# A change to a kernel

A Trainium2 kernel in raw Bass. Each change is traced through the code before it is run; then its result is given, and at the end why.

## The inputs

From the reference program:

~~~python
D_MODEL = 1024
BATCH = 1
SEQ = 512
DEPTH = 1
HEAD_DIM = 64
ROPE_THETA = 10000.0
EPS = 1e-6
ATTN_SCALE = HEAD_DIM ** -0.5
Q_BLOCK = 128
DSA_HEADS = 8
DSA_Q_RANK = 256
DSA_KV_RANK = 128
IDX_HEADS = 8
IDX_DIM = 64
IDX_SCALE = IDX_HEADS ** -0.5 * IDX_DIM ** -0.5
DSA_TOPK_MAX = 256
NSA_HEADS = 8
NSA_KV_HEADS = 2
NSA_GROUP = NSA_HEADS // NSA_KV_HEADS
CMP_BLOCK = 32
CMP_STRIDE = 16
SLC_BLOCK = 64
SLC_COUNT = 16
WINDOW = 512
FORCE_BONUS = 1e4
MIX_WIDTH = DSA_HEADS * HEAD_DIM + NSA_HEADS * HEAD_DIM
IN_SIZES = (DSA_Q_RANK, DSA_KV_RANK, IDX_DIM, IDX_HEADS,
            NSA_HEADS * HEAD_DIM, 3 * 2 * NSA_KV_HEADS * HEAD_DIM, NSA_HEADS * 3)
IN_WIDTH = sum(IN_SIZES)
MEM_LEN = 256
XATTN_HEADS = 4
XATTN_HEAD_DIM = 128
D_FF = 4 * D_MODEL
GRID_W = 64
CTX_LEN = 256
N_ADA = 6
HG_HEADS = 8
HG_DK = 128
HG_DV = 128
HG_CHUNK = 64
CONV_CH = 1024
CONV_K = 31
ATT_HEADS = 8
ATT_KV_HEADS = 4
ATT_GROUP = ATT_HEADS // ATT_KV_HEADS
HEAD_DIM_2 = 128
PEER_HEADS = 8
def setup_inputs(seed=0):
    out = dict(first_inputs(seed))
    for name, value in second_inputs(seed + 1).items():
        if name != "x":
            out[name + "_2"] = value
    return out
def setup_inputs(seed=0):
    import zlib
    import numpy as np
    out = dict(_drawn_inputs(seed))
    spreads = {}
    factors = {'dsa_ckv_g': 4.19,
     'dsa_qn_g': 6.202,
     'dsa_kn_g': 6.979,
     'nsa_qn_g': 6.222,
     'nsa_kn_g': 5.336,
     'norm2_g': 7.792,
     'mem_norm_g': 5.128,
     'xq_norm_g': 7.234,
     'xk_norm_g': 7.205,
     'norm3_g': 4.834,
     'conv_b_2': 60.778,
     'conv_ln_g_2': 19.187,
     'conv_ln_b_2': 19.49,
     'att_qn_g_2': 11.268}
    for name, (base, spread) in spreads.items():
        noise = np.random.default_rng([zlib.crc32(name.encode()), seed]).standard_normal(out[name].shape)
        drawn = base * np.exp(spread * noise) if base else spread * noise
        out[name] = __import__('jax').numpy.asarray(drawn.astype(out[name].dtype))
    for name, factor in factors.items():
        out[name] = (out[name] * factor).astype(out[name].dtype)
    return out
~~~

## The kernel

This version passes the check below. Parts that the changes do not touch are left out, as marked.

~~~python
from contextlib import ExitStack
import numpy as np
import concourse.bass as bass
from concourse import mybir
F32 = mybir.dt.float32
U32 = mybir.dt.uint32
U8 = mybir.dt.uint8
ALU = mybir.AluOpType
ACT = mybir.ActivationFunctionType
AX = mybir.AxisListType.X
EPS = 1e-6
NEG = -1.0e30
# ... lines 13 to 29 left out
class Panel:
    pass
def build(nc, d, out):
    ctx = ExitStack()
    with ctx:
# ... lines 35 to 37 left out
        A = ctx.enter_context(nc.sbuf_tensor("arena", [128, NF], F32))
        LM = ctx.enter_context(nc.sbuf_tensor("lmask", [128, 15 * 128], U8))
        PS = ctx.enter_context(nc.psum_tensor("ps", [128, 8, 512], F32))
        ENG = ("pe", "act", "dve", "pool")
        es = {e: sem("s_" + e) for e in ENG}
        cnt = {e: 0 for e in ENG}
        q = {e: [] for e in ENG + ("sp",)}
        pend = {e: [] for e in ENG}
# ... lines 46 to 77 left out
        def now(*ens):
            return [(es[e], cnt[e]) for e in (ens or ENG) if cnt[e]]
        def barrier():
            for e in ENG:
                pend[e] = pend[e] + [t for o, t in zip(ENG, [(es[o], cnt[o]) for o in ENG]) if t[1] and (o != e or e == "pe")]
# ... lines 83 to 88 stand in the diff
            def run(e):
                for w, v in ts:
                    e.wait_ge(w, v)
                e.dma_start(dst, src).then_inc(s, 16)
            q[en].append(run)
            return (s, 16)
        def panel(src, n):
            i = len(panels)
# ... lines 97 to 103 stand in the diff
                    w, v = panels[i - NSLOT].done
# ... lines 105 to 110 stand in the diff
            o = top[0]
            top[0] += n
            assert top[0] <= NF, top[0]
            return A[:, o:o + n]
        RING = take(NSLOT * 4096)
        X = take(4096).rearrange("p (i n) -> p i n", i=4)
        HTf = take(4096)
        HT = HTf.rearrange("p (k n) -> p k n", k=8)
        CTf = take(2048)
        CT = CTf.rearrange("p (k n) -> p k n", k=8)
# ... lines 121 to 123 left out
        SC = take(16).rearrange("p (k r) -> p k r", r=2)
        MODf = take(32)
        MOD = MODf.rearrange("p (f r) -> p f r", r=2)
        BASE = top[0]
        def cs(n):
            o, w = CST[n]
            return CS[:, o:o + w]
        def pr(n, i=0, w=None):
            o, ww = PAR[n]
            return PR[:, o + i:o + (ww if w is None else i + w)]
        ID = cs("id")
        def bc(ap, n):
            return ap.unsqueeze(2).broadcast_to([ap.shape[0], ap.shape[1], n])
        def rep(ap, n):
            return ap.unsqueeze(1).broadcast_to([ap.shape[0], n, ap.shape[1]])
        free = [None] * 8
        turn = {}
        def bank(*which):
            which = which or tuple(range(8))
            k = turn.get(which, 0)
            turn[which] = k + 1
            return which[k % len(which)]
        def mm(ps, lhsT, rhs, *after, start=True, stop=True, inc=None):
            return op("pe", lambda e: e.matmul(ps, lhsT, rhs, start=start, stop=stop), *after,
                      inc=stop if inc is None else inc)
        def tp(ps, src, *after, inc=False):
            return op("pe", lambda e: e.transpose(ps, src, ID[0:src.shape[0], 0:src.shape[0]]), *after, inc=inc)
        def act(o, i, f, *after, **kw):
            return op("act", lambda e: e.activation(o, i, f, **kw), *after)
        def ts(o, i, s1, s2, o0, o1, *after, en="dve"):
            if o1 is None:
                return op(en, lambda e: e.tensor_scalar(o, i, s1, None, o0), *after)
            return op(en, lambda e: e.tensor_scalar(o, i, s1, s2, o0, o1), *after)
        def tt(o, a, b, f, *after, en="dve"):
            return op(en, lambda e: e.tensor_tensor(o, a, b, f), *after)
        def stt(o, a, s, b, f0, f1, *after):
            return op("dve", lambda e: e.scalar_tensor_tensor(out=o, in0=a, scalar=s, in1=b, op0=f0, op1=f1), *after)
        def red(o, i, f, *after, **kw):
            return op("dve", lambda e: e.tensor_reduce(o, i, AX, f, **kw), *after)
        def cp(en, o, i, *after):
            if en == "act":
                return act(o, i, ACT.Copy, *after)
            return op(en, lambda e: e.tensor_copy(o, i), *after)
# ... lines 167 to 172 left out
        def rstd(o, ss, n, *after):
            t = ts(o, ss, 1.0 / n, EPS, ALU.mult, ALU.add, *after)
            w = o.shape[-1]
            return op("pool", lambda e: e.tensor_tensor(o, o, MH[0:o.shape[0], 0:w], ALU.pow), t)
        def norm_t(src, nt, g, dst, xn, st, *after):
            for i in range(nt):
                t = act(xn[:, i, :], src[:, i, :], ACT.Square, *after, accum_out=st[:, i:i + 1])
            t = rstd(st[:, 4:4 + nt], st[:, 0:nt], 1024, t)
            for i in range(nt):
                t = ts(xn[:, i, :], src[:, i, :], st[:, 4 + i:5 + i], None, ALU.mult, None, t)
            return trans(xn, nt, dst, t, g=g)
# ... lines 184 to 196 left out
        def mm_tok(hT, nk, w, n, nt, evac, *after, banks=(), p=None, i0=0):
            for i in range(nt):
                b = bank(*banks)
                for k in range(nk):
                    t = mm(PS[:, b, 0:n], hT[:, k, (i0 + i) * 128:(i0 + i + 1) * 128], w[:, k, :], after, free[b],
                           start=k == 0, stop=k == nk - 1)
                free[b] = evac(i, PS[:, b, 0:n], t)
            return t
# ... lines 205 to 211 left out
            return t
# ... lines 213 to 229 stand in the diff
                x = sb[j % len(sb)][:, 0:u["S"]]
                z["x"], z["r"] = x, r
                if u["mask"] is not None:
# ... lines 233 to 235 left out
                    src = x
                else:
                    t = red(r[:, 0:1], z["ps"], ALU.max, z["s"], sbr[j % len(sb)])
                    src = z["ps"]
# ... lines 240 to 255 left out
            def pv(j):
                u, z = units[j], st[j]
                b = bank(6, 7)
                dv = u["v"][0].shape[-1]
                for a, v in enumerate(u["v"]):
                    t = mm(PS[:, b, 0:dv], z["p"][:, a * 128:(a + 1) * 128], v, z["t"], free[b], start=a == 0,
                           stop=a == len(u["v"]) - 1)
                ptr[j % len(pt)] = t
# ... lines 264 to 278 stand in the diff
            return p.ap.rearrange("p (k n) -> p k n", k=k)
        def heads(ap, w):
            return ap.rearrange("p (h d) -> p h d", d=w)
        top[0] = BASE
        PJf = take(7040)
        PJ = PJf.rearrange("p (i n) -> p i n", i=4)
        Tf = take(9216)
        T = Tf.rearrange("p (h t) -> p h t", h=18)
# ... lines 287 to 300 stand in the diff
        l_lat = load(LAT, d["w_lat"])
        ROWD = nc.dram_tensor("ada_rows", (8, 512), F32, kind="Internal").ap()
        s_row = [sem("s_row0"), sem("s_row1")]
        def ada_steps():
# ... lines 305 to 307 left out
            for c in range(12):
# ... lines 309 to 322 left out
                else:
                    def put(e, c=c, o=o, t2=t2):
                        e.wait_ge(*t2)
                        e.dma_start(ROWD[c - 4:c - 3, :], o[0:1, :]).then_inc(s_row[c % 2], 16)
                    q["act"].append(put)
                yield
        ada = ada_steps()
        def drain(g, n):
            for _ in range(n):
                if next(g, 0) == 0:
                    return
# ... lines 334 to 337 left out
        for c in range(4):
# ... lines 339 to 344 stand in the diff
        KC = take(64).rearrange("p (g n) -> p g n", g=2)
        BV = take(512).rearrange("p (g n) -> p g n", g=2)
        GT = take(96).rearrange("p (i n) -> p i n", i=4)
        WI = take(32).rearrange("p (i n) -> p i n", i=4)
# ... lines 349 to 354 left out
        CK = HTf[:, 1024:1536].rearrange("p (k n) -> p k n", k=1)
# ... lines 356 to 379 left out
        t_q = trans(PJ[:, :, 256:384], 4, CK, t_c, g=pr("ckv"), nk=1)
# ... lines 381 to 409 left out
        t_n = latent_rstd(0, latent(0))
        for i in range(4):
            RI, t = RIS[i % 2], t_n
# ... lines 413 to 419 stand in the diff
            tt(V, V, bc(r30, 64), ALU.mult)
# ... lines 421 to 440 left out
        barrier()
# ... lines 442 to 444 left out
        top[0] = U1
        KB = take(1024).rearrange("p (l n) -> p l n", l=32)
# ... lines 447 to 451 left out
        for src, dst, pe in ((KT, KB, pr("pe", 0, 32)), (VT, VB1, pr("pe", 32, 32))):
            zero(dst[:, :, 31:32])
            tt(dst[:, 0:16, 0:31], src[:, 0:496].rearrange("p (n l) -> p l n", l=16), bc(pe[:, 0:16], 31), ALU.add, t_kv)
# ... lines 455 to 460 stand in the diff
            t_k = mm(PS[0:32, b, 0:128], KB[:, l, :], pk.ap[:, l * 128:(l + 1) * 128], pk.tok, t, free[b], start=l == 0, stop=l == 31)
        pk.done = t_k
        free[b] = cp("act", KCT[0:32, :], PS[0:32, b, 0:128], t_k)
        pv_ = panel(d["w_cmp"][1], 4096)
        b = bank()
        for l in range(32):
# ... lines 467 to 472 stand in the diff
                t = cp("dve", BV[32 * r:32 * r + 32, g, 64 * r:64 * r + 64], PS[32 * r:32 * r + 32, b, 64 * g:64 * g + 64], t_v)
        free[b] = t
# ... lines 475 to 488 left out
        for g in range(2):
            b = bank()
            t1 = tp(PS[:, b, 0:32], KC2[0:32, 128 * g:128 * g + 128], t, free[b], inc=True)
            free[b] = cp("act", KC[:, g, :], PS[:, b, 0:32], t1)
# ... lines 493 to 534 stand in the diff
                for _ in range(16):
# ... lines 536 to 552 stand in the diff
            t_p = act(SC_, SC_, ACT.Exp, t, scale=SCALE)
# ... lines 554 to 564 left out
            yield
# ... lines 566 to 638 stand in the diff
            return now("dve")
        def to(buf):
# ... lines 641 to 670 stand in the diff
                return ts(OX[:, qt, 128 * h:128 * h + 128], ps, ri, None, ALU.mult, None, t)
            return f
        softmax_units([dict(q=QXT[:, h, 128 * qt:128 * qt + 128], k=KXT[:, h, :], S=256, mask=None, scale=128 ** -0.5, ev="act",
                            v=[VX[:, a, 128 * h:128 * h + 128] for a in range(2)], out=o_x(qt, h))
                       for qt in range(4) for h in range(4)], SB, PT, RW)
# ... lines 676 to 692 stand in the diff
                t = act(o, ps, ACT.Relu, t)
# ... lines 694 to 696 left out
        for c in range(8):
# ... lines 698 to 706 stand in the diff
                    for k in range(8):
                        t = mm(PS[:, b, :], AT[:, 8 * kk + k, 128 * i:128 * i + 128], w[:, k, :], p.tok, t_a, free[b],
                               start=kk == 0 and k == 0, stop=kk == 3 and k == 7, inc=k == 7)
# ... lines 710 to 716 stand in the diff
        def spill(e):
            for s, v in n_x:
                e.wait_ge(s, v)
            e.dma_start(XS, X.rearrange("p i n -> p (i n)")).then_inc(s_spill, 16)
# ... lines 721 to 738 stand in the diff
        OT = X.rearrange("p i n -> p (i n)").rearrange("p (k n) -> p k n", k=8)
        LNT = -87.33654475055310898
        ASIDE = [12, 13, 10, 11] + list(range(18, 24))
        NA = len(ASIDE)
        GD = nc.dram_tensor("aside", (NA, 128, 2048), F32, kind="Internal").ap()
        s_gd = [sem(f"s_gd{j}") for j in range(NA)]
# ... lines 745 to 768 left out
        aside = aside_units()
        CVD = nc.dram_tensor("conv", (128, 4096), F32, kind="Internal").ap()
        s_cv = [sem(f"s_cv{k}") for k in range(8)]
        late = []
        def taps(o):
# ... lines 774 to 785 left out
            for k in range(8):
# ... lines 787 to 801 left out
                (late if k > 4 else q["pool"]).append(put)
# ... lines 803 to 812 stand in the diff
            TFo = top[0]
            TF = take(2048)
            KDT = [take(512) for _ in range(2)]
            STt = take(4096).rearrange("p (d h c v) -> p d h c v", d=2, h=4, c=4)
            EL = take(64)
            Z = top[0]
            assert Z + 5184 <= NF - 1024, (Z + 5184, NF)
            KFc, KBc, BFc, BBc = [take(1024) for _ in range(4)]
            Vc = take(1024).rearrange("p (i n) -> p i n", i=2)
            top[0] = Z
            PTf = take(1024)
# ... lines 824 to 847 stand in the diff
            p.done = mm_feat(HT, 8, w3(p, 8), 4, 512, e_q, p.tok)
            for j, kk, zz, kkc, zzc in ((2, KF, BF, KFc, BFc), (4, KBk, BB, KBc, BBc)):
# ... lines 850 to 902 stand in the diff
                    rk[h % 2] = t
                    for a, c in enumerate(order):
                        ps = PS[:, b, 128 * c:128 * c + 128]
                        e1 = el[:, nc_ * h + c:nc_ * h + c + 1]
# ... lines 907 to 912 left out
# ... lines 913 to 924 stand in the diff
            for hp in range(2):
# ... lines 926 to 975 left out
                for dr, kk, bb_ in ((0, kf2, bf2), (1, kb2, bb2)):
                    for w in (64, 32, 16, 8, 4, 2, 1):
                        W = WL[lv % 4]
# ... lines 979 to 990 left out
                W = WL[0]
# ... lines 992 to 1009 left out
            barrier()
# ... lines 1011 to 1019 left out
# ... lines 1020 to 1026 stand in the diff
        W1 = top[0]
# ... lines 1028 to 1034 left out
        ST = take(64)
# ... lines 1036 to 1038 left out
        def merge(br, src, wname, sg, hook=None, dep=None):
# ... lines 1040 to 1102 left out
        def more_norm():
            drain(norm, 1)
        for j, buf in ((16, KA), (17, VA)):
# ... lines 1106 to 1108 left out
        drain(norm, 10 ** 6)
# ... lines 1110 to 1138 left out
        def more_prep():
            q_made.append(1)
            drain(prep, 1)
# ... lines 1142 to 1144 left out
        merge(1, CV, "w_cv", (SGf, OTf[:, 0:2048]), lambda: drain(prep, 4), ts_[-1])
        drain(prep, 10 ** 6)
        barrier()
# ... lines 1148 to 1150 left out
        barrier()
        SB = [QAf[:, 768 * j:768 * j + 768] for j in range(3)]
        PT = [KAf[:, 768 * j:768 * j + 768] for j in range(2)]
# ... lines 1154 to 1162 left out
        barrier()
        top[0] = W1
# ... lines 1165 to 1172 left out
        ST = take(64)
# ... lines 1174 to 1177 left out
        barrier()
# ... lines 1179 to 1184 left out
        barrier()
# ... lines 1186 to 1189 left out
        def layer_norm(x, tmp, g, b, st, o=None):
# ... lines 1191 to 1198 left out
        po = [panel(d["w_o2"][c], 4096) for c in range(2)]
# ... lines 1200 to 1220 left out
        barrier()
        top[0] = W2 + 256
# ... lines 1223 to 1228 left out
        def query(c):
            def e_p(a, ps, t):
                r = cp("act", qp(4 * c + a), ps, t)
                if c:
                    drain(chosen, 8)
# ... lines 1234 to 1324 left out
        def gather(tab, i, j):
# ... lines 1326 to 1331 left out
            op("pool", lambda e: e.indirect_dma_start(GB[k], None, tab, bass.IndirectOffsetOnAxis(ap=idx, axis=0))
               .then_inc(s_gb[k], 16), gb_free[k], t_sel[i, j // 16], inc=False)
# ... lines 1334 to 1337 left out
        def weigh(i, j0):
            c = slice(j0, j0 + BL)
            x, w, y = DOT[i % 2][:, c], WG[i % 2][:, c], T3[:, 0:BL]
            tt(y, x, x, ALU.mult)
            ts(y, y, 0.044715, 1.0, ALU.mult, ALU.add)
            t = tt(y, y, x, ALU.mult)
            t = act(y, y, ACT.Sigmoid, t, scale=2.0 * 0.7978845608028654)
            tt(w, x, GS[i][:, c], ALU.mult, now("pe"))
            return tt(w, w, y, ALU.mult, t)
# ... lines 1347 to 1395 left out
        for (tab, i, j), (k, t) in ahead(seq):
# ... lines 1397 to 1400 left out
            else:
                t1 = add_row(i, j, k, t, t_w[i, j // BL])
                if j == 127:
                    drain(finish(i, t1), 10 ** 6)
# ... lines 1405 to 1450 left out
    cm = np.zeros((128, 512), f)
# ... lines 1452 to 1528 left out
~~~

## The check

Each version is built for the chip and then run in the instruction-level simulator with its race detector on. The run must end, and the outputs must be finite and agree with the reference within bounds. A version can fail by a data race, a semaphore race, a deadlock, NaN or inf, wrong values, a read of memory that it has not written, or a refusal by the build. The simulator fills memory that was never written with NaN and refuses most reads of bytes that still belong to an earlier tile. The race detector takes semaphore waits and drains, with what follows from them, as order. Queue order serves between TensorE's matmuls and transposes, except in the row-tile case below; on another engine it does not order a compute instruction's write after an earlier compute instruction's read, whatever the distance. It also counts as data races, when nothing orders them, two engines on one PSUM bank and 32-partition quadrant, reads included; two matmuls from different row tiles of one tiling mode into one bank and quadrant; and two Pool instructions in which different Q7 cores both read or both write the same 16 partitions, the cores being counted from each operand's start partition. A wait on an engine's compute instruction covers its earlier compute instructions. Most reads of SBUF or PSUM bytes last written under another tensor's name are refused, padding included.

## Change 1, to the kernel above

~~~diff
--- before.py
+++ after.py
@@ -83,6 +83,7 @@
         NSLOT = 3
         slot_sem = [sem(f"s_w{i}") for i in range(NSLOT)]
         panels = []
+        loads = [0] * NSLOT
         def load(dst, src, *after, en="sp"):
             s = sem(f"s_l{len(q[en])}{en}")
             ts = list(flat(after))
@@ -97,7 +98,8 @@
             p = Panel()
             p.done = None
             p.ap = RING[:, (i % NSLOT) * 4096:(i % NSLOT) * 4096 + n]
-            p.tok = (slot_sem[i % NSLOT], 16 * (i // NSLOT + 1))
+            loads[i % NSLOT] += 1
+            p.tok = (slot_sem[i % NSLOT], 16 * loads[i % NSLOT])
             panels.append(p)
             def run(e):
                 if i >= NSLOT:
@@ -105,6 +107,14 @@
                     e.wait_ge(w, v)
                 e.dma_start(p.ap, src).then_inc(slot_sem[i % NSLOT], 16)
             q["sp"].append(run)
+            return p
+        def scratch():
+            i = len(panels)
+            p = Panel()
+            p.done = None
+            p.ap = RING[:, (i % NSLOT) * 4096:(i % NSLOT) * 4096 + 4096]
+            p.tok = panels[i - NSLOT].done
+            panels.append(p)
             return p
         top = [0]
         def take(n):
@@ -213,17 +223,18 @@
         def softmax_units(units, sb, pt, rows, hook=None):
             n = len(units)
             st = [dict() for _ in range(n)]
+            deep = all(u["S"] <= 512 for u in units)
             ptr = [None] * len(pt)
             sbr = [None] * len(sb)
             def qk(j):
                 u, z = units[j], st[j]
-                b = 2 * (j % 2)
+                b = j % 4 if deep else 2 * (j % 2)
                 z["b"] = b
                 S = u["S"]
                 for c in range(0, S, 512):
                     w = min(512, S - c)
                     z["s"] = mm(PS[:, b + c // 512, 0:w], u["q"], u["k"][:, c:c + w], u.get("dep"), free[b])
-                z["ps"] = PS[:, b:b + 2, :].rearrange("p a n -> p (a n)")[:, 0:S]
+                z["ps"] = PS[:, b:b + 1 + (not deep), :].rearrange("p a n -> p (a n)")[:, 0:S]
             def sm(j):
                 u, z = units[j], st[j]
                 r = rows[j % 4]
@@ -264,15 +275,16 @@
                 r = z["r"]
                 op("dve", lambda e: e.reciprocal(r[:, 3:4], r[:, 2:3]), z["e"])
                 free[b] = u["out"](PS[:, b, 0:dv], r[:, 3:4], t)
-            for j in range(n + 2):
+            lag = 2 if deep else 1
+            for j in range(n + lag + 1):
                 if j < n:
                     qk(j)
-                if 0 <= j - 1 < n:
-                    tr(j - 1)
+                if 0 <= j - lag < n:
+                    tr(j - lag)
                 if j < n:
                     sm(j)
-                if 0 <= j - 2 < n:
-                    pv(j - 2)
+                if 0 <= j - lag - 1 < n:
+                    pv(j - lag - 1)
                 if hook:
                     hook(j)
         def w3(p, k):
@@ -287,14 +299,16 @@
         U0 = top[0]
         XN = take(4096).rearrange("p (i n) -> p i n", i=4)
         ST = take(64)
-        l_x = load(X, d["x"].rearrange("a (i p) n -> p (a i) n", p=128))
+        l_x = [load(X[:, i, :], d["x"][0, 128 * i:128 * i + 128, :]) for i in range(4)]
         l_p = load(PR, d["par"])
         l_c = load(CS, d["cst"])
-        LMF = take(1920)
-        l_m = load(LMF, d["lm"])
         zero(MH, en="pool", v=-0.5)
-        cp("pool", LM[:, :], LMF, l_m)
-        t_h = norm_t(X, 4, pr("n1"), HT, XN, ST, l_x, l_c, l_p)
+        for i in range(4):
+            t = act(XN[:, i, :], X[:, i, :], ACT.Square, l_x[i], accum_out=ST[:, i:i + 1])
+        t = rstd(ST[:, 4:8], ST[:, 0:4], 1024, t)
+        for i in range(4):
+            t = ts(XN[:, i, :], X[:, i, :], ST[:, 4 + i:5 + i], None, ALU.mult, None, t)
+        t_h = trans(XN, 4, HT, t, l_c, l_p, g=pr("n1"))
         top[0] = U0 + 7232
         LAT = take(2176)
         RB = take(1024)
@@ -339,6 +353,9 @@
             n = 512 if c < 3 else 224
             p = panel(d["w_in"][c] if c < 3 else d["w_in_b"], 8 * n)
             p.done = mm_tok(HT, 8, w3(p, 8), n, 4, to_proj(512 * c, n), p.tok, t_h)
+        top[0] = U0 + 4160
+        LMF = take(1920)
+        cp("pool", LM[:, :], LMF, load(LMF, d["lm"]))
         barrier()
         top[0] = U0
         VD = take(256).rearrange("p (i n) -> p i n", i=4)
@@ -413,7 +430,8 @@
             if i < 3:
                 t_n = latent_rstd(i + 1, latent(i + 1))
             V = heads(RI, 64)
-            drain(ada, 4)
+            if i < 3:
+                drain(ada, 4)
             r30 = SS[:, 64 + 32 * (i % 2):94 + 32 * (i % 2)]
             zero(r30[:, 8:16], t, v=1.0)
             zero(r30[:, 25:26], v=1.0)
@@ -455,6 +473,7 @@
             t = tt(dst[:, 16:32, 0:31], src[:, 16:512].rearrange("p (n l) -> p l n", l=16), bc(pe[:, 16:32], 31), ALU.add)
         for r in range(4):
             t = cp("dve", VB[:, :, r, :], VB1)
+        drain(ada, 1)
         pk = panel(d["w_cmp"][0], 4096)
         b = bank()
         for l in range(32):
@@ -467,6 +486,7 @@
             t_v = mm(PS[:, b, 0:128], VB[:, l, :, :].rearrange("p r n -> p (r n)"), pv_.ap[:, l * 128:(l + 1) * 128], pv_.tok, t, free[b],
                      start=l == 0, stop=l == 31)
         pv_.done = t_v
+        drain(ada, 10)
         zero(BV)
         for g in range(2):
             for r in range(4):
@@ -493,42 +513,98 @@
         barrier()
         MEf = CTf
         l_me = load(MEf.rearrange("p (i n) -> p i n", i=2), d["mem"].rearrange("a (i p) n -> p (a i) n", p=128), now(), [(r, 64) for r in s_row], en="pool")
+        def head_norm_steps(x, nh, w, g, sq, st):
+            v = heads(x, w)
+            tt(sq, x, x, ALU.mult)
+            yield
+            red(st[:, 0:nh], heads(sq, w), ALU.add)
+            t = rstd(st[:, 32:32 + nh], st[:, 0:nh], w)
+            yield
+            tt(v, v, bc(st[:, 32:32 + nh], w), ALU.mult, t)
+            yield
+            tt(v, v, rep(g, nh), ALU.mult)
+            yield
+        def memory_steps():
+            sc = scratch()
+            MT = sc.ap[:, 0:2048].rearrange("p (k n) -> p k n", k=8)
+            KXf, SQ = sc.ap[:, 2048:3072], sc.ap[:, 3072:4096]
+            KX = KXf.rearrange("p (i n) -> p i n", i=2)
+            ME = MEf.rearrange("p (i n) -> p i n", i=2)
+            for i in range(2):
+                t = act(SQ, ME[:, i, :], ACT.Square, l_me, sc.tok, accum_out=STM[:, i:i + 1])
+                yield
+            t = rstd(STM[:, 4:6], STM[:, 0:2], 1024, t)
+            yield
+            for i in range(2):
+                t = ts(ME[:, i, :], ME[:, i, :], STM[:, 4 + i:5 + i], None, ALU.mult, None, t)
+                yield
+            for k in range(8):
+                b = bank(6, 7)
+                for i in range(2):
+                    t1 = tp(PS[:, b, 128 * i:128 * i + 128], ME[:, i, 128 * k:128 * k + 128], t, free[b], inc=i == 1)
+                free[b] = act(MT[:, k, :], PS[:, b, 0:256], ACT.Copy, t1, scale=pr("nm")[:, k:k + 1])
+                yield
+            t = now("act")
+            for n, buf in (("w_xk", KX), ("w_xv", VX)):
+                p = panel(d[n][0], 4096)
+                for i in range(2):
+                    p.done = mm_tok(MT, 8, w3(p, 8), 512, 1, lambda _, ps, t: cp("act", buf[:, i, :], ps, t), p.tok, t,
+                                    banks=(6, 7), i0=i)
+                    yield
+            pend["dve"] = pend["dve"] + now("act")
+            yield from head_norm_steps(KXf, 8, 128, pr("xkn"), SQ, STM)
+            t = now("dve")
+            for h in range(4):
+                b = bank(6, 7)
+                for i in range(2):
+                    sc.done = tp(PS[:, b, 128 * i:128 * i + 128], KX[:, i, 128 * h:128 * h + 128], t, free[b], inc=i == 1)
+                free[b] = cp("act", KXT[:, h, :], PS[:, b, 0:256], sc.done)
+                yield
+        for e in ENG:
+            pend[e] = pend[e] + [(r, 64) for r in s_row]
         top[0] = U1
         ID_S = take(512)
-        RL = [take(512) for _ in range(2)]
+        RL = [take(512) for _ in range(3)]
         M8 = take(8)
         MKS = [take(512) for _ in range(2)]
-        SB = [take(512) for _ in range(3)]
-        PT = [take(512) for _ in range(2)]
+        SB = [take(512) for _ in range(4)]
+        PT = [take(512) for _ in range(3)]
         RW = [take(8) for _ in range(4)]
         O = [take(1024) for _ in range(2)]
         SC_ = take(256)
         PC = take(256).rearrange("p (g n) -> p g n", g=2)
         SM = take(32)
+        STM = take(64)
+        KXT = CTf[:, 0:1024].rearrange("p (h n) -> p h n", h=4)
+        VX = CTf[:, 1024:2048].rearrange("p (i n) -> p i n", i=2)
         OT = HT
         SCALE = 64 ** -0.5
+        ORDER = (0, 1, 2, 3)
+        at = {qt: n for n, qt in enumerate(ORDER)}
         def before(qt):
             S = (qt + 1) * 128
             qs = slice(qt * 128, qt * 128 + 128)
             cm = cs("cm")[:, (3 - qt) * 128:512]
             if qt:
-                rl_r = [None, None]
+                rl_r = [None] * 3
                 todo = []
                 def weigh(h, r, t):
                     if h == 0:
-                        rl_r[0] = ts(ID_S[:, 0:S], r, WI[:, qt, 0:1], None, ALU.mult, None, t)
+                        rl_r[h % 3] = ts(ID_S[:, 0:S], r, WI[:, qt, 0:1], None, ALU.mult, None, t)
                     else:
-                        rl_r[h % 2] = stt(ID_S[:, 0:S], r, WI[:, qt, h:h + 1], ID_S[:, 0:S], ALU.mult, ALU.add, t)
+                        rl_r[h % 3] = stt(ID_S[:, 0:S], r, WI[:, qt, h:h + 1], ID_S[:, 0:S], ALU.mult, ALU.add, t)
                 for h in range(8):
                     hs = slice(64 * (h % 2), 64 * (h % 2) + 64)
                     b = bank(6, 7)
                     t = mm(PS[:, b, 0:S], T[hs, 4 + h // 2, qs], T[hs, 13, 0:S], free[b])
-                    r = RL[h % 2][:, 0:S]
-                    t = free[b] = act(r, PS[:, b, 0:S], ACT.Relu, t, rl_r[h % 2])
+                    r = RL[h % 3][:, 0:S]
+                    t = free[b] = act(r, PS[:, b, 0:S], ACT.Relu, t, rl_r[h % 3])
                     todo.append((h, r, t))
                     yield
-                    if h:
+                    if h > 1:
                         weigh(*todo.pop(0))
+                yield
+                weigh(*todo.pop(0))
                 weigh(*todo.pop(0))
                 wk = ID_S[:, 0:S]
                 tt(wk, wk, cm, ALU.add)
@@ -536,17 +612,20 @@
                     yield
                     op("dve", lambda e, wk=wk: e.max(M8, wk))
                     op("dve", lambda e, wk=wk: e.match_replace(wk, M8, wk, -3.0e38))
-                ts(MKS[qt % 2][:, 0:S], wk, -2.0e38, NEG, ALU.is_ge, ALU.mult)
-            o = O[qt % 2]
+                ts(MKS[at[qt] % 2][:, 0:S], wk, -2.0e38, NEG, ALU.is_ge, ALU.mult)
+            o = O[at[qt] % 2]
             sc4 = SC_.rearrange("p (j r n) -> p j r n", j=4, r=2)
             mc = rep(cs("mc")[:, 32 * qt:32 * qt + 32], 4)
+            made = []
             for r in range(2):
                 b = bank(6, 7)
                 hs = slice(64 * r, 64 * r + 64)
                 for j in range(4):
                     t = mm(PS[:, b, 32 * j:32 * j + 32], T[hs, 8 + j, qs], KC[hs, j // 2, :], free[b], inc=j == 3)
-                yield
+                made.append((b, t))
+            for r, (b, t) in enumerate(made):
                 free[b] = tt(sc4[:, :, r, :], PS[:, b, 0:128].rearrange("p (j n) -> p j n", j=4), mc, ALU.add, t)
+            yield
             s3 = heads(SC_, 32)
             red(SM[:, 0:8], s3, ALU.max)
             t = tt(s3, s3, bc(SM[:, 0:8], 32), ALU.subtract)
@@ -566,73 +645,90 @@
             b = bank(6, 7)
             for g in range(2):
                 t1 = mm(PS[:, b, 256 * g:256 * g + 256], PC[:, g, :], BV[:, g, :], t, free[b])
-            free[b] = tt(heads(o[:, 512:1024], 64), heads(PS[:, b, :], 64), bc(SM[:, 16:24], 64), ALU.mult, t1, o_read[qt % 2])
+            free[b] = tt(heads(o[:, 512:1024], 64), heads(PS[:, b, :], 64), bc(SM[:, 16:24], 64), ALU.mult, t1, o_read[at[qt] % 2])
+            yield
             yield
         def after(qt):
-            o = O[qt % 2]
+            o = O[at[qt] % 2]
             t_o = now("dve")
             for k in range(0, 8, 4):
                 b = bank(6, 7)
                 for a in range(4):
                     t = tp(PS[:, b, a * 128:(a + 1) * 128], o[:, (k + a) * 128:(k + a + 1) * 128], free[b], t_o, inc=a == 3)
-                o_read[qt % 2] = t
+                o_read[at[qt] % 2] = t
                 free[b] = cp("act", OT[:, k:k + 4, qt * 128:qt * 128 + 128], PS[:, b, :].rearrange("p (a n) -> p a n", n=128), t)
         def o_dsa(qt, h):
             def f(ps, ri, t):
-                return ts(O[qt % 2][:, 64 * h:64 * h + 64], ps, ri, None, ALU.mult, None, t, o_read[qt % 2])
+                return ts(O[at[qt] % 2][:, 64 * h:64 * h + 64], ps, ri, None, ALU.mult, None, t, o_read[at[qt] % 2])
             return f
         def o_nsa(qt, h, br):
-            oo = O[qt % 2][:, 512 + 64 * h:576 + 64 * h]
+            oo = O[at[qt] % 2][:, 512 + 64 * h:576 + 64 * h]
             def f(ps, ri, t):
                 tt(SM[:, 24:25], ri, GT[:, qt, 3 * h + br:3 * h + br + 1], ALU.mult, t)
                 return stt(oo, ps, SM[:, 24:25], oo, ALU.mult, ALU.add)
             return f
         units = []
-        for qt in range(4):
+        for qt in ORDER:
             S = (qt + 1) * 128
             qs = slice(qt * 128, qt * 128 + 128)
             cm = cs("cm")[:, (3 - qt) * 128:512]
             for h in range(8):
                 hs = slice(64 * (h % 2), 64 * (h % 2) + 64)
                 g = h // 4
-                units.append(dict(q=T[hs, h // 2, qs], k=T[hs, 12, :], S=S, mask=MKS[qt % 2][:, 0:S] if qt else cm, scale=SCALE,
+                units.append(dict(q=T[hs, h // 2, qs], k=T[hs, 12, :], S=S, mask=MKS[at[qt] % 2][:, 0:S] if qt else cm, scale=SCALE,
                                   ev="act", v=[VD[:, a, :] for a in range(qt + 1)], out=o_dsa(qt, h)))
                 for br, kk, vv in ((1, 14, 1352), (2, 16, 1608)):
                     units.append(dict(q=T[hs, 8 + h // 2, qs], k=T[hs, kk + g, :], S=S, mask=cm, scale=SCALE, ev="act",
                                       v=[PJ[:, a, vv + 64 * g:vv + 64 * g + 64] for a in range(qt + 1)], out=o_nsa(qt, h, br)))
         o_read = [None, None]
-        drain(before(0), 100)
-        coming = [before(qt) for qt in (1, 2, 3)]
+        drain(before(ORDER[0]), 100)
+        coming = [before(qt) for qt in ORDER[1:]]
         def hook(j):
-            qt, r = divmod(j, 24)
-            if r == 2 and qt:
-                after(qt - 1)
-            if qt < 3:
-                drain(coming[qt], 1 + r % 3 // 2 if r < 23 else 100)
+            n, r = divmod(j, 24)
+            if r == 3 and n:
+                after(ORDER[n - 1])
+            if j >= 44:
+                drain(memory, 1)
+            if n < 3:
+                drain(coming[n], 1 + r % 3 // 2 if r < 23 else 100)
+        memory = memory_steps()
         softmax_units(units, SB, PT, RW, hook)
+        drain(memory, 100)
         barrier()
-        after(3)
+        after(ORDER[3])
         barrier()
         def add_x(c):
             def f(i, ps, t):
                 x = X[:, i, c * 512:(c + 1) * 512]
                 return tt(x, x, ps, ALU.add, t)
             return f
-        for c in range(2):
-            p = panel(d["w_out"][c], 4096)
-            p.done = mm_tok(OT, 8, w3(p, 8), 512, 4, add_x(c), p.tok)
+        def proj_norm(src, nk, ws, g, dst, *after):
+            t_n = [None] * 4
+            def turn(i):
+                for k in (0, 4):
+                    b = bank()
+                    for a in range(4):
+                        t = tp(PS[:, b, a * 128:(a + 1) * 128], XN[:, i, (k + a) * 128:(k + a + 1) * 128], t_n[i], free[b],
+                               inc=a == 3)
+                    free[b] = tt(dst[:, k:k + 4, 128 * i:128 * i + 128], PS[:, b, :].rearrange("p (a n) -> p a n", n=128),
+                                 bc(g[:, k:k + 4], 128), ALU.mult, t)
+            for i in range(4):
+                for c in range(2):
+                    p, w = ws[c]
+                    p.done = mm_tok(src, nk, w, 512, 1, lambda _, ps, t: add_x(c)(i, ps, t), p.tok, after, i0=i)
+                t = act(XN[:, i, :], X[:, i, :], ACT.Square, now("dve"), accum_out=ST[:, i:i + 1])
+                t = rstd(ST[:, 4 + i:5 + i], ST[:, i:i + 1], 1024, t)
+                if i:
+                    turn(i - 1)
+                t_n[i] = ts(XN[:, i, :], X[:, i, :], ST[:, 4 + i:5 + i], None, ALU.mult, None, t)
+            turn(3)
+            return now("dve")
+        top[0] = BASE
+        XN = take(4096).rearrange("p (i n) -> p i n", i=4)
+        ST = take(64)
+        po = [panel(d["w_out"][c], 4096) for c in range(2)]
+        t_h = proj_norm(OT, 8, [(p, w3(p, 8)) for p in po], pr("n2"), HT)
         barrier()
-        def head_norm_steps(x, nh, w, g, sq, st):
-            v = heads(x, w)
-            tt(sq, x, x, ALU.mult)
-            yield
-            red(st[:, 0:nh], heads(sq, w), ALU.add)
-            t = rstd(st[:, 32:32 + nh], st[:, 0:nh], w)
-            yield
-            tt(v, v, bc(st[:, 32:32 + nh], w), ALU.mult, t)
-            yield
-            tt(v, v, rep(g, nh), ALU.mult)
-            yield
         def head_norm(*a):
             for _ in head_norm_steps(*a):
                 pass
@@ -641,30 +737,27 @@
             def f(i, ps, t):
                 return cp(ev(), buf[:, i, :], ps, t)
             return f
-        top[0] = BASE
-        ME = MEf.rearrange("p (i n) -> p i n", i=2)
-        XN = take(4096).rearrange("p (i n) -> p i n", i=4)
-        ST = take(64)
-        KXf, VXf, KXTf, QXf, QXTf, OXf, OXTf, SQ = [take(n) for n in (1024, 1024, 1024, 2048, 2048, 2048, 2048, 2048)]
-        KX, VX, QX, OX = [a.rearrange("p (i n) -> p i n", n=512) for a in (KXf, VXf, QXf, OXf)]
-        KXT, QXT, OXT = [a.rearrange("p (h n) -> p h n", h=4) for a in (KXTf, QXTf, OXTf)]
-        SB = [take(256) for _ in range(3)]
-        PT = [take(256) for _ in range(2)]
+        QXf, QXTf, OXf, OXTf, SQ = [take(2048) for _ in range(5)]
+        QX, OX = [a.rearrange("p (i n) -> p i n", n=512) for a in (QXf, OXf)]
+        QXT, OXT = [a.rearrange("p (h n) -> p h n", h=4) for a in (QXTf, OXTf)]
+        SB = [take(256) for _ in range(4)]
+        PT = [take(256) for _ in range(3)]
         RW = [take(8) for _ in range(4)]
-        t_h = norm_t(ME, 2, pr("nm"), CT, XN, ST, l_me)
-        for nm, buf in (("w_xk", KX), ("w_xv", VX)):
-            p = panel(d[nm][0], 4096)
-            p.done = mm_tok(CT, 8, w3(p, 8), 512, 2, to(buf), p.tok, t_h)
-        barrier()
-        t = head_norm(KXf, 8, 128, pr("xkn"), SQ[:, 0:1024], ST)
-        trans(KX, 2, KXT, t, nk=4)
-        barrier()
-        t_h = norm_t(X, 4, pr("n2"), HT, XN, ST)
+        t_q = [None] * 4
+        def turn_q(i):
+            b = bank()
+            for h in range(4):
+                t = tp(PS[:, b, 128 * h:128 * h + 128], QX[:, i, 128 * h:128 * h + 128], t_q[i], free[b], inc=h == 3)
+            free[b] = cp("act", QXT[:, :, 128 * i:128 * i + 128], PS[:, b, :].rearrange("p (a n) -> p a n", n=128), t)
         p = panel(d["w_xq"][0], 4096)
-        p.done = mm_tok(HT, 8, w3(p, 8), 512, 4, to(QX), p.tok, t_h)
-        barrier()
-        t = head_norm(QXf, 16, 128, pr("xqn"), SQ, ST)
-        trans(QX, 4, QXT, t, nk=4)
+        for i in range(4):
+            p.done = mm_tok(HT, 8, w3(p, 8), 512, 1, lambda _, ps, t: cp("act", QX[:, i, :], ps, t), p.tok, t_h, i0=i)
+            pend["dve"] = pend["dve"] + now("act")
+            drain(head_norm_steps(QX[:, i, :], 4, 128, pr("xqn"), SQ[:, 0:512], ST), 10)
+            if i:
+                turn_q(i - 1)
+            t_q[i] = now("dve")
+        turn_q(3)
         barrier()
         def o_x(qt, h):
             def f(ps, ri, t):
@@ -676,17 +769,13 @@
         barrier()
         t_h = trans(OX, 4, OXT, nk=4)
         p = panel(d["w_xo"], 4096)
-        for c in range(2):
-            p.done = mm_tok(OXT, 4, w3(p, 4)[:, :, 512 * c:512 * c + 512], 512, 4, add_x(c), p.tok, t_h)
+        t_h = proj_norm(OXT, 4, [(p, w3(p, 4)[:, :, 512 * c:512 * c + 512]) for c in range(2)], pr("n3"), HT, t_h)
         barrier()
-        top[0] = BASE
-        XN = take(4096).rearrange("p (i n) -> p i n", i=4)
-        ST = take(64)
+        top[0] = BASE + 4160
         CXf = A[:, NF - 2048:NF]
         CX = CXf.rearrange("p (i n) -> p i n", i=2)
         l_cx = load(CX, d["ctx"].rearrange("a (i p) n -> p (a i) n", p=128), now(), en="pool")
         AT = take(16384).rearrange("p (k n) -> p k n", k=32)
-        t_h = norm_t(X, 4, pr("n3"), HT, XN, ST)
         def relu2(c):
             def f(a, ps, t):
                 o = AT[:, 4 * c + a, :]
@@ -698,9 +787,23 @@
             p = panel(d["w_ff_in"][c], 4096)
             p.done = mm_feat(HT, 8, w3(p, 8), 4, 512, relu2(c), p.tok, t_h)
         t_a = now("dve")
+        def modulated(src, nt, dst, r, k, t_x):
+            b = bank(0, 1, 2, 3)
+            for i in range(nt):
+                t = tp(PS[:, b, i * 128:(i + 1) * 128], src[:, i, k * 128:(k + 1) * 128], free[b], t_x, inc=i == nt - 1)
+            o, ps = dst[:, k, :], PS[:, b, 0:128 * nt]
+            if k % 2:
+                free[b] = act(o, ps, ACT.Identity, t, scale=MOD[:, 8 + k, r:r + 1], bias=MOD[:, k, r:r + 1])
+            else:
+                free[b] = ts(o, ps, MOD[:, 8 + k, r:r + 1], MOD[:, k, r:r + 1], ALU.mult, ALU.add, t)
         for c in range(2):
             for kk in range(4):
                 p = panel(d["w_ff_out"][4 * c + kk], 4096)
+                if c == 1 and kk == 2:
+                    for k in range(4):
+                        modulated(X, 4, HT, 0, k, t_x0)
+                    for k in range(8):
+                        modulated(CX, 2, CT, 1, k, l_cx)
                 w = w3(p, 8)
                 for i in range(4):
                     b = 4 * c + i
@@ -710,7 +813,7 @@
                     if kk == 3:
                         free[b] = add_x(c)(i, PS[:, b, :], t)
                 p.done = t
-        barrier()
+            t_x0 = now("dve")
         XS = nc.dram_tensor("x_spill", (128, 4096), F32, kind="Internal").ap()
         s_spill = sem("s_spill")
         n_x = now()
@@ -721,18 +824,8 @@
         q["pool"].append(spill)
         top[0] = BASE
         W0 = top[0]
-        t_m = None
-        for src, nt, dst, r in ((X, 4, HT, 0), (CX, 2, CT, 1)):
-            for k in range(8):
-                b = bank()
-                for i in range(nt):
-                    t = tp(PS[:, b, i * 128:(i + 1) * 128], src[:, i, k * 128:(k + 1) * 128], free[b], l_cx if r else None,
-                           inc=i == nt - 1)
-                o, ps = dst[:, k, :], PS[:, b, 0:128 * nt]
-                if k % 2:
-                    free[b] = act(o, ps, ACT.Identity, t, t_m, scale=MOD[:, 8 + k, r:r + 1], bias=MOD[:, k, r:r + 1])
-                else:
-                    free[b] = ts(o, ps, MOD[:, 8 + k, r:r + 1], MOD[:, k, r:r + 1], ALU.mult, ALU.add, t, t_m)
+        for k in range(4, 8):
+            modulated(X, 4, HT, 0, k, now("dve"))
         barrier()
         for e in ENG:
             pend[e].append((s_spill, 16))
@@ -803,10 +896,13 @@
                 if k < 2:
                     fetch(6 + k)
                 yield
+        quota = [0]
         def fill(n):
-            for _ in range(n):
+            for _ in range(min(n, quota[0])):
+                quota[0] -= 1
                 next(aside, 0)
         for gq in range(2):
+            quota[0] = 4 * NA
             top[0] = W0
             Q, KF, KBk, BF, BB = [take(2048) for _ in range(5)]
             V = take(2048).rearrange("p (i n) -> p i n", i=4)
@@ -824,24 +920,59 @@
             QFB = [take(1024) for _ in range(2)]
             WL = [take(1024) for _ in range(2)] + QFB
             STx = take(64)
-            conv = taps(TFo) if gq else iter(())
+            side_work = [taps(TFo)] if gq else []
+            def side_steps(n):
+                while n and side_work:
+                    if next(side_work[0], 0) == 0:
+                        side_work.pop(0)
+                    else:
+                        n -= 1
+            def c3(ap):
+                return ap.rearrange("p (c t) -> p c t", t=128)
+            def log_sums(B, n, back, lf):
+                act(lf, B, ACT.Abs, t_lf)
+                yield
+                act(lf, lf, ACT.Exp, scale=-1.0)
+                yield
+                t = act(lf, lf, ACT.Ln, bias=1.0)
+                yield
+                stt(lf, B, 0.0, lf, ALU.min, ALU.subtract, t)
+                yield
+                ts(lf, lf, LNT, None, ALU.max, None)
+                yield
+                for c in range(0, n, 128):
+                    op("dve", lambda e, c=c: e.tensor_tensor_scan(B[:, c:c + 128], cs("one"), lf[:, c:c + 128], 0.0,
+                                                                  ALU.mult, ALU.add))
+                    if c % 512 == 384:
+                        yield
+                if back:
+                    e1 = EL[:, 48:48 + n // 128]
+                    tt(lf, lf, B, ALU.subtract)
+                    cp("dve", e1.unsqueeze(2), c3(B)[:, :, 127:128])
+                    yield
+                    tt(c3(B), c3(lf), bc(e1, 128), ALU.add)
+                    yield
+            t_lf = now("dve")
+            STf = A[:, TFo + 3072:TFo + 7168]
+            logs = [[log_sums(BFc, 1024, False, TF[:, 0:1024]), log_sums(BF, 2048, False, STf[:, 0:2048])],
+                    [log_sums(BBc, 1024, True, TF[:, 1024:2048]), log_sums(BB, 2048, True, STf[:, 2048:4096])]]
             def e_q(f, ps, t):
                 o = Q[:, 512 * f:512 * f + 512]
                 t = act(o, ps, ACT.Sigmoid, t)
                 r = tt(o, o, ps, ALU.mult, t)
-                drain(conv, 10)
+                side_steps(10 if gq else 2)
                 return r
             def e_z(kk, zz, n):
                 def f(a, ps, t):
                     act(kk[:, n * a:n * a + n], ps, ACT.Sigmoid, t, scale=-1.0)
                     r = cp("act", zz[:, n * a:n * a + n], ps)
-                    drain(conv, 11 if n == 512 else 6)
+                    side_steps((11 if n == 512 else 6) if gq else 2)
                     return r
                 return f
             def e_v(buf):
                 def f(i, ps, t):
                     r = cp("act", buf[:, i, :], ps, t)
-                    drain(conv, 10)
+                    side_steps(10 if gq else 3)
                     return r
                 return f
             p = panel(d["w_in2"][gq], 4096)
@@ -850,53 +981,40 @@
                 p = panel(d["w_in2"][j + gq], 4096)
                 mm_feat(HT, 8, w3(p, 8), 4, 512, e_z(kk, zz, 512), p.tok)
                 p.done = mm_feat(CT, 8, w3(p, 8), 4, 256, e_z(kkc, zzc, 256))
+                if gq == 0:
+                    side_work += logs[j // 4]
             p = panel(d["w_in2"][6 + gq], 4096)
             mm_tok(HT, 8, w3(p, 8), 512, 4, e_v(V), p.tok)
             p.done = mm_tok(CT, 8, w3(p, 8), 512, 2, e_v(Vc))
             t_v = now("act", "dve")
+            side_steps(10 ** 6)
             if gq:
-                drain(conv, 10 ** 6)
+                fill(16)
                 q["pool"] += late
                 for e in ENG:
                     pend[e] = pend[e] + [(x, 16) for x in s_cv]
-            def c3(ap):
-                return ap.rearrange("p (c t) -> p c t", t=128)
-            def log_sums(B, n, back):
-                lf = TF[:, 0:n]
-                act(lf, B, ACT.Abs, now("dve"))
-                act(lf, lf, ACT.Exp, scale=-1.0)
-                t = act(lf, lf, ACT.Ln, bias=1.0)
-                stt(lf, B, 0.0, lf, ALU.min, ALU.subtract, t)
-                fill(n // 512)
-                ts(lf, lf, LNT, None, ALU.max, None)
-                for c in range(0, n, 128):
-                    op("dve", lambda e, c=c: e.tensor_tensor_scan(B[:, c:c + 128], cs("one"), lf[:, c:c + 128], 0.0,
-                                                                  ALU.mult, ALU.add))
-                if back:
-                    tt(lf, lf, B, ALU.subtract)
-                    cp("dve", EL[:, 0:n // 128].unsqueeze(2), c3(B)[:, :, 127:128])
-                    tt(c3(B), c3(lf), bc(EL[:, 0:n // 128], 128), ALU.add)
-            def states(dr, K, B, v, nc_, first):
-                n = 512 * (nc_ // 4) if nc_ == 4 else 256
-                kd = TF[:, 0:4 * n]
+                t_lf = now("dve")
+                side_work += logs[0] + logs[1]
+                side_steps(10 ** 6)
+            def decay(dr, nc_, B, kd, el):
                 edge = 127 if dr == 0 else 0
-                ne = 4 * nc_
-                el = EL[:, 16 * dr:16 * dr + ne]
                 cp("dve", el.unsqueeze(2), c3(B)[:, :, edge:edge + 1])
                 t = tt(c3(kd), bc(el, 128), c3(B), ALU.subtract)
                 act(el, el, ACT.Exp, t)
-                t = act(kd, kd, ACT.Exp)
-                t_kd = tt(kd, kd, K, ALU.mult, t)
+                return act(kd, kd, ACT.Exp)
+            def states(dr, nc_, kd, el, t_kd, v, first):
+                n = 128 * nc_
                 rk = [None, None]
                 order = list(range(nc_)) if dr == 0 else list(range(nc_))[::-1]
                 for h in range(4):
+                    fill(1 if gq == 0 else 0)
                     kt = KDT[h % 2]
                     b = bank(0, 1, 2, 3)
                     for c in range(nc_):
                         t = tp(PS[:, b, 128 * c:128 * c + 128], kd[:, n * h + 128 * c:n * h + 128 * c + 128], t_kd, free[b],
                                inc=c == nc_ - 1)
                     t_kt = free[b] = cp("act", kt[:, 0:128 * nc_], PS[:, b, 0:128 * nc_], t, rk[h % 2])
-                    b = bank(4, 5, 6, 7)
+                    b = bank(4, 5)
                     for c in range(nc_):
                         t = mm(PS[:, b, 128 * c:128 * c + 128], kt[:, 128 * c:128 * c + 128], v[:, c, 128 * h:128 * h + 128],
                                t_kt, t_v, free[b])
@@ -913,12 +1031,19 @@
                         elif a < 3:
                             o = STt[:, dr, h, order[a + 1], :]
                             free[b] = stt(o, STt[:, dr, h, c, :], e1, ps, ALU.mult, ALU.add, t)
-            for B, n, back in ((BFc, 1024, False), (BBc, 1024, True), (BF, 2048, False), (BB, 2048, True)):
-                log_sums(B, n, back)
-            states(0, KFc, BFc, Vc, 2, True)
-            states(1, KBc, BBc, Vc, 2, True)
-            states(0, KF, BF, V, 4, False)
-            states(1, KBk, BB, V, 4, False)
+            kdc = [TF[:, 1024 * dr:1024 * dr + 1024] for dr in range(2)]
+            elc = [EL[:, 32 + 8 * dr:40 + 8 * dr] for dr in range(2)]
+            kdx = [A[:, Z + 2048 * dr:Z + 2048 * dr + 2048] for dr in range(2)]
+            elx = [EL[:, 16 * dr:16 * dr + 16] for dr in range(2)]
+            t_d = [decay(dr, 2, (BFc, BBc)[dr], kdc[dr], elc[dr]) for dr in range(2)]
+            t_k = [tt(kdc[dr], kdc[dr], (KFc, KBc)[dr], ALU.mult, t_d[dr]) for dr in range(2)]
+            t_d = [decay(dr, 4, (BF, BB)[dr], kdx[dr], elx[dr]) for dr in range(2)]
+            t_x = []
+            for dr in range(2):
+                states(dr, 2, kdc[dr], elc[dr], t_k[dr], Vc, True)
+                t_x.append(tt(kdx[dr], kdx[dr], (KF, KBk)[dr], ALU.mult, t_d[dr]))
+            for dr in range(2):
+                states(dr, 4, kdx[dr], elx[dr], t_x[dr], V, False)
             barrier()
             Of = TF
             O3 = Of.rearrange("p (i n) -> p i n", i=4)
@@ -1020,7 +1145,7 @@
             p.done = mm_tok(HT, 8, w3(p, 8), 512, 4, e_g, p.tok)
             trans(O3, 4, OT[:, 4 * gq:4 * gq + 4, :], now("dve"), nk=4)
             barrier()
-        fill(100)
+        assert next(aside, 0) == 0
         top[0] = W0
         MIXf = take(4096)
         MIX = MIXf.rearrange("p (i n) -> p i n", i=4)
~~~

### Trace

1. Hunks in order.
- `loads`: `slot_sem` value counted per slot.
- `scratch()`: a RING slot without a DMA.
- `softmax_units`: `deep` uses banks 0-3, `lag` 2.
- X loaded in four DMAs, norm inlined, LMF load moved to `U0 + 4160`.
- `drain(ada, ...)` redistributed.
- `memory_steps`: scratch slot, CTf, STM, banks 6/7; `s_row` waits added to `pend`.
- RL 3, SB 4, PT 3; `before` reordered; `hook` shifted.
- `proj_norm`, `turn_q`; KXT and VX moved into CTf.
- `modulated` inside the `w_ff_out` loop, barrier dropped.
- `quota`, `side_work`, `log_sums` as generators, `decay`/`states` split, final `assert`.

2. Slot semaphore. `scratch` takes an index and no increment, and `loads` counts only real DMAs, so tokens stay 16, 32, ... per slot. `w_xk` and `w_xv` take the next two slots; `w_out[0]` takes the scratch slot and waits on `sc.done`, the last KX transpose. SQ is last read by DVE before `t = now("dve")`, which those transposes wait on; MT is read by earlier TensorE instructions. The slot is released in order.

3. The moved LMF load. `load(LMF, d["lm"])` carries no `after`. LMF spans `U0+4160` to `U0+6080`; XN spans `U0` to `U0+4096` and ST reaches `U0+4160`; LAT starts at `U0+7232`. These are the offsets LMF had before, with no earlier writer. Later users: the Pool copy waits on the load, and `barrier()` follows it. On the SP queue the load sits behind the `w_in_b` panel, whose wait is met by matmuls. No overlap and no cycle.

4. `ada` counts. Before: 4x4 = 16 steps at this place; now 12 + 1 + 10, so the generator is still exhausted. ROWD rows c=4..11 give four increments on each `s_row`, total 64, as awaited. Whether ada's buffers (RB at `U0+7232+2176`) overlap `KB`/`VB` from `U1` depends on sizes that are left out.

5. Lag. Loop order is qk(j), tr(j-2), sm(j), pv(j-3). `rows[j % 4]`: pv(j-3) reads the rows of unit j-3; sm(j+1) rewrites that row next trip. The reciprocal reading `r[:, 2:3]` and the `out` reading `r[:, 3:4]` are DVE; the ScalarE write in sm(j+1) follows a DVE token issued later. SB: sm(j) writes slot j%4, tr(j-4) was issued two trips before, so `sbr` is set. PT: tr(j-2) writes slot (j-2)%3, last read by pv(j-5), issued at trip j-2. The 768-wide call is not deep and keeps lag 1.

6. Hook. pv of unit 23 is issued at j=26, before hook(26); `after(0)` runs at j=27. `before(1)` writes `O[1]`, first use. `before(2)` drains during j=24..47 and writes `O[0][:, 512:1024]` at its end, with `o_read[0]` set at j=27. Its steps before that write exceed 25 (8+1+16), and by j=27 about 5 are drawn. Unit 48 first writes `O[0][:, 0:64]` at j=51 under `o_read[0]`. MKS[1] is rewritten late in `before(3)`, after sm(47). For n=4 no hook reaches r=3 (last j=98, r=2), so `after(3)` stays single.

7. Banks 6/7 with more users. Does any yield fall between a PSUM write and `free[b]`? The `made` block now has none: two bank calls give 6 and 7 in some order, both read before the `yield`. The r=0 and r=1 matmuls use different row halves and go to different banks. In the indexer loop consecutive h alternate row halves; each waits on `free[b]`, the evacuation of the prior write. In `memory_steps` every `free[b]` is set before the yield. This part closes.

8. RL. With `h > 1`, weigh(h-2) is issued after the yield of h. Relu h=3 writes RL[0] waiting on `rl_r[0]`, set by weigh(0) at h=2. h=7 writes RL[1], weigh(4) was issued at h=6. Pops: six in the loop plus two, eight in all.

9. `memory_steps` in CTf. KXT is `CTf[0:1024]` = ME tile 0, VX is `CTf[1024:2048]` = ME tile 1. ME is read by the TensorE transposes; VX is written by ScalarE after later matmuls, whose token covers those transposes. The Square writes SQ twice on ScalarE, write after write, under `sc.tok`. MT is written by ScalarE after that wait. The DVE scale of ME waits on `rstd`, which follows both Square reads. STM: `[0:8]`, `[32:40]` within 64. `tt(sq, x, x)` on DVE is covered by `pend["dve"] + now("act")`. The lambda with `buf`, `i` is called inside `mm_tok` at once. Steps: 2+1+2+8+4+4+4 = 25, within j=44..98.

10. `proj_norm(OT, ..., HT)`: `OT = HT`, so source and destination alias. turn(i-1) writes columns `128*(i-1)` of HT; the matmuls of tile i-1 read those columns earlier, and the turn's `tt` waits on a later transpose. Tile i+1 reads other columns. Values survive. XN at BASE overlays PJ, dead behind the barrier. Two panels live at once fit three slots; each `done` ends at tile 3. In the FF stage XN is dead and AT sits at `BASE + 4160` as before.

11. `modulated` inside the FF loop. c=0 uses banks 0-3, c=1 banks 4-7. At c=1, kk=2 banks 0-3 are free through `free[b]` from `add_x(0)`. It reads X columns 0..511 (k<4), final at `t_x0`. HT was read by FF-in matmuls, covered by the transpose token. CT overwrites KXT/VX, dead since the barriers. The `spill` waits on `now()`. k=4..7 wait on `now("dve")`. The open groups in banks 4-7 are untouched.

12. `log_sums` as side work, gq=0. `t_lf` is read when the generator first runs. `act(lf, B, Abs)` follows the ScalarE copies into B, since `logs[0]` is appended after the j=2 panel (2//4=0) and `logs[1]` after j=4. The `stt` waits on the Ln token, covering those copies. The scan overwrites B after it. STf: TF 2048 + KDT 1024 = 3072, so STf is exactly STt; `states` writes STt on DVE later. The four `lf` regions are disjoint. `EL[48:64]` takes 16 at most. Steps in the j=4 panel: 16 drawn; `logs[0]` holds 7+9 = 16, and `logs[1]` is absent until its B is written.

13. gq=1. `taps` uses the TFo area; the `s_cv` waits enter `pend` before the Abs writes. `fill(16)` precedes them; `aside_units` is left out.

14. `decay`. `kdx[0]` = Z..Z+2048 = KFc, KBc; `kdx[1]` = BFc, BBc; Vc at Z+4096 is spared. The writers are DVE `tt`s issued after the DVE reads in `t_k` and the first `decay`. This is a same-engine write after read, ordered only if `op` chains DVE instructions; printed lines such as `tt(y, x, x)` followed by `ts(y, y, ...)` carry no token, so the chaining must sit in `op`, which is left out. ScalarE never reads KFc..BBc after the covered Abs. `kdc` in TF: the ScalarE accesses of `lf` precede the `stt` wait. `elc` 32..48, `elx` 0..32, disjoint. `bank(4, 5)` leaves 6/7 alone.

15. The assert. NA = 10, quota 40 per gq. gq=0 lost 12 fills from `log_sums` and gains 16 in `states`; gq=1 has `fill(16)`. Whether the generator is exactly exhausted depends on left-out lines.

16. Weighing. No printed line yields a certain fault. The riskiest new access is the HT write in `turn`, aliasing `src`, closed by `tt(dst[...], ..., t)` waiting on a transpose issued after that tile's matmuls. Open items are ada's buffers, the assert and `op`. The forecast is a pass, with a data race as the likeliest alternative.

Verdict before the run: it passes the check (chance of passing: 62 in 100).

### Result

The version passed the check.

## Why change 1 passed

A near version failed with a data race:

~~~text
PsumBankConflict: PSUM bank conflict (core 0): PE WRITE(ps) and the earlier PE WRITE(ps) both use PSUM bank 6, partitions 0-31, and nothing orders them: the earlier instruction is PE instruction #454 and engine PE is only synchronized with PE instructions through #450. PSUM collision: two Tensor Engine matmuls from different row tiles (stationary operands at SBUF partitions 0 and 64, tiling mode 64x128) write the same PSUM bank quadrant (partitions 0-127 and 0-127) without ordering. The PE array runs different row tiles of one tiling mode concurrently; on trn2 this is NRT error 1004 (PSUM_COLLISION) at 4 or more fp32 columns per matmul and silently wrong sums at 1-2 columns.
[cut]
~~~

From that version to this one:

~~~diff
--- before.py
+++ after.py
@@ -617,12 +617,13 @@
             sc4 = SC_.rearrange("p (j r n) -> p j r n", j=4, r=2)
             mc = rep(cs("mc")[:, 32 * qt:32 * qt + 32], 4)
-            b = bank(6, 7)
+            made = []
             for r in range(2):
+                b = bank(6, 7)
                 hs = slice(64 * r, 64 * r + 64)
                 for j in range(4):
-                    t = mm(PS[:, b, 128 * r + 32 * j:128 * r + 32 * j + 32], T[hs, 8 + j, qs], KC[hs, j // 2, :], free[b],
-                           inc=r == 1 and j == 3)
-            for r in range(2):
-                free[b] = tt(sc4[:, :, r, :], PS[:, b, 128 * r:128 * r + 128].rearrange("p (j n) -> p j n", j=4), mc, ALU.add, t)
+                    t = mm(PS[:, b, 32 * j:32 * j + 32], T[hs, 8 + j, qs], KC[hs, j // 2, :], free[b], inc=j == 3)
+                made.append((b, t))
+            for r, (b, t) in enumerate(made):
+                free[b] = tt(sc4[:, :, r, :], PS[:, b, 0:128].rearrange("p (j n) -> p j n", j=4), mc, ALU.add, t)
             yield
             s3 = heads(SC_, 32)
~~~

The tightest place was the compressed-score block in `before`. Its r=0 and r=1 matmuls take `T[hs, 8 + j, qs]` with `hs = slice(64 * r, 64 * r + 64)`, so the stationary operands start at partitions 0 and 64, two row tiles. The change removed the `yield` between the halves, so they are now issued back to back.

The deciding rule stands in the check's description, the message and the Trainium skill, "PSUM — Partial Sum Buffer", which agree: different row tiles of one tiling mode may not write one bank and 32-partition quadrant at the same time, and queue order does not separate them.

The near version called `b = bank(6, 7)` once, outside the `r` loop, and put the halves at columns `128 * r`. All eight matmuls waited only on the same old `free[b]`, so disjoint columns did not help. The message reports bank 6 and partitions 0 and 64. The two versions differ only in this block and this one passed, so that pair is these two halves.

Here `b = bank(6, 7)` stands inside the loop, and `turn` alternates, so each half gets its own bank. Both `free[b]` entries are set from `made` before the `yield`. The kernel before the change also called `bank(6, 7)` per `r`, and it set the first half's `free[b]` before it issued the second half. A run on the chip: not run.

The trace in hindsight. Step 7 decided it: the two row halves "go to different banks".

The count in step 12, "`logs[0]` holds 7+9 = 16", is right. `log_sums(BFc, 1024, False, ...)` yields 5+2 = 7 times, and `log_sums(BF, 2048, False, ...)` yields 5+4 = 9 times, so that sum stands; the 16 draws (8 evacuations, 2 each) stand too.

Steps 4, 13, 14 and 15 rested on left-out lines: ada's buffers, `op`, `aside_units`. The passed check settles the assert in step 15, which runs while the kernel is built, the overlap doubt in step 4 and the same-engine ordering doubt in step 14.

To carry over. When a change moves matmuls of one tiling mode, whose stationary operands start at partitions 0 and 64 and which write the same 32-partition quadrants, next to each other, check that each half takes its own PSUM bank or that a wait on a token that follows the other half, or an explicit drain, stands between them; disjoint columns of one bank are not enough.
